# A change to a kernel

A Trainium2 kernel in raw Bass. Each change is traced through the code before it is run; then its result is given, and at the end why.

## The inputs

From the reference program:

~~~python
D_MODEL = 1024
BATCH = 1
SEQ = 256
DEPTH = 2
N_META = 16
N_MIXERS = 2
N_A_LAYERS = (DEPTH + 1) // 2
N_B_LAYERS = DEPTH // 2
DA_HEADS = 8
DA_HEAD_DIM = D_MODEL // (2 * DA_HEADS)
DA_V_DIM = 2 * DA_HEAD_DIM
Q_BLOCK = 128
SUBLN_EPS = 1e-5
RW_HEAD_DIM = 64
RW_HEADS = D_MODEL // RW_HEAD_DIM
RW_DECAY_LORA = 64
RW_AAA_LORA = 64
RW_GATE_LORA = 160
RW_N_MIX = 6
RW_LNX_EPS = 64e-5
D_FF = 2816
N_EXPERTS = 8
TOP_K = 2
D_FF_EXPERT = 3584
LN_EPS = 1e-5
DEEPNORM_ALPHA = (2.0 * DEPTH) ** 0.25
DEEPNORM_BETA = (8.0 * DEPTH) ** -0.25
N_HEADS = 8
HEAD_DIM = 128
ATTN_WIDTH = N_HEADS * HEAD_DIM
IDX_HEADS = 16
IDX_DIM = 64
TOPK_MAX = 256
D_RNN = 1408
RNN_BLOCKS = 16
RNN_BLOCK_DIM = D_RNN // RNN_BLOCKS
CONV_WIDTH = 4
LRU_C = 8.0
ROPE_THETA = 10000.0
NORM_EPS = 1e-6
SPLIT_SIZES = (ATTN_WIDTH, ATTN_WIDTH, ATTN_WIDTH, ATTN_WIDTH,
               IDX_HEADS * IDX_DIM, IDX_DIM, IDX_HEADS,
               D_RNN, D_RNN, D_MODEL, D_MODEL)
N_IN = sum(SPLIT_SIZES)
def setup_inputs(seed=0):
    out = dict(first_inputs(seed))
    for name, value in second_inputs(seed + 1).items():
        if name != "x":
            out[name + "_2"] = value
    return out
def setup_inputs(seed=0):
    import zlib
    import numpy as np
    out = dict(_drawn_inputs(seed))
    spreads = {}
    factors = {'attn_lam_q1': 3.078,
     'attn_lam_k2': 6.847,
     'attn_subln_g': 3.672,
     'rw_a0': 3.207,
     'rw_k_k': 4.384,
     'rw_lnx_g': 4.879,
     'rw_lnx_b': 3.946,
     'moe_b_router': 3.097,
     'norm_g_2': 3.511,
     'conv_b_2': 3.013,
     'b_rg_2': 8.0,
     'b_ig_2': 8.0,
     'final_g_2': 2.776}
    for name, (base, spread) in spreads.items():
        noise = np.random.default_rng([zlib.crc32(name.encode()), seed]).standard_normal(out[name].shape)
        drawn = base * np.exp(spread * noise) if base else spread * noise
        out[name] = __import__('jax').numpy.asarray(drawn.astype(out[name].dtype))
    for name, factor in factors.items():
        out[name] = (out[name] * factor).astype(out[name].dtype)
    return out
~~~

## The kernel

This version passes the check below. Parts that the changes do not touch are left out, as marked.

~~~python
import concourse.bass as bass
from concourse import mybir
from collections import Counter
import numpy as np
F32 = mybir.dt.float32
I32 = mybir.dt.int32
F32R = mybir.dt.float32r
ALU = mybir.AluOpType
ACT = mybir.ActivationFunctionType
AX = mybir.AxisListType.X
MUL, ADD, SUB, MAX = ALU.mult, ALU.add, ALU.subtract, ALU.max
D = 1024
KC = 8
NMETA = 16
SEQ = 256
T = NMETA + SEQ
# ... lines 17 to 23 left out
CAP = 96
# ... lines 25 to 27 left out
FE = 3584
NE = 8
# ... lines 30 to 44 left out
SIGNALS = {event: name for name, events in {
# ... lines 46 to 57 left out
    "route": "logits top_logit odds mk count flag ht rank rows",
# ... lines 59 to 66 left out
    "moe": "picks xe gate_row rank_row scattered gate up yt y_hi y_lo slots dense_in dense_out",
    "moe_mm": "row_mm xe_mm scattered_mm turn_mm slots_mm dense_mm dense_out_mm"}.items() for event in events.split()}
class Engine:
# ... lines 70 to 73 left out
    def sig(self, event, *key, sem=None, by=1):
        s = sem or f"{SIGNALS.get(event, event)}{self.side}_{self.name}"
        self.count[s] += by
        self.last = self.counted[(event, *key)] = (s, self.count[s])
        return self.sem(s), by
    def own(self):
        return self.sig("order", self.name, self.side, self.count[f"order{self.side}_{self.name}"])
    def also(self, event, *key):
        self.counted[(event, *key)] = self.last
    def wait_ge(self, token):
        if token is None or self.passed.get(token[0], 0) >= token[1]:
            return
        self.passed[token[0]] = token[1]
        self.e.wait_ge(self.sem(token[0]), token[1])
    def at(self, event, *key):
        if not self.known:
            return None
        return self.known[(event, *key)]
class Stream:
    def __init__(self, name, slots, parts):
        self.name, self.slots, self.parts = name, slots, parts
        self.loads, self.pieces, self.of = [], [], {}
    def add(self, key, pairs, views=()):
        m = len(self.loads)
        self.of[key] = m
# ... lines 99 to 110 left out
        before = m - len(self.slots)
# ... lines 112 to 123 left out
def build(nc, A, out, known=None, stages=99):
# ... lines 125 to 143 left out
    H = tile3("H", KC, T)
    flag = tile("flag", 1, I32)
    RAW_AT = top[0]
    RAW = [tile(f"raw{i}", 2048) for i in range(NRAW)]
    PARTS_AT = top[0]
    PARTS = [(tile(f"wh{i}", D, F32R), tile(f"wl{i}", D, F32R)) for i in range(NPART)]
    ARENA = top[0]
    PS = nc.alloc_psum_tensor("PS", [128, 8, 512], F32)
# ... lines 152 to 160 left out
    def bank(event, *key, b=None):
        if b is None:
            b = turn[0] % 8
            turn[0] += 1
        before, holder[b] = holder.get(b), (event, *key)
        bank_of[(event, *key)] = b
        return b, before
# ... lines 168 to 246 left out
    def project_unit(pe, st, event, i, m, X, Tn, x_event=None, b=None):
        n, (wh, wl) = piece(pe, st)
        b, before = bank(event, i, b=b)
# ... lines 250 to 256 left out
        pe.also(event + ".mm", i)
    def contract_pe(pe, st, event, nf, X, Tn, x_event=None, banks=None, layer=None):
        def key(i):
            return i if layer is None else (layer, i)
        for half in range(2):
            bs = []
            for j in range(4):
                bs.append(bank(event, key(4 * half + j), b=banks[j] if banks else None))
            for g0 in range(0, nf, 2):
                n, (wh, wl) = piece(pe, st)
                g1 = min(g0 + 2, nf)
                for f in range(g0, g1):
                    if x_event:
                        pe.wait_ge(pe.at(*x_event, f))
                    for j in range(4):
# ... lines 272 to 276 left out
                        if f == nf - 1 and j < 3:
                            t.then_inc(*pe.sig("contracted", st.name, n, j))
                            pe.also(event + ".mm", key(4 * half + j))
                t.then_inc(*used(pe, st, n))
                if g1 == nf:
                    pe.also(event + ".mm", key(4 * half + 3))
# ... lines 283 to 287 left out
    def norm_pe(pe, key, after, Tn=T):
        for what, X, ev in (("sum", H, after), ("var", LNQ, ("ln_sq", key))):
            b, before = bank("ln_" + what, key)
# ... lines 291 to 296 left out
    def norm_act(act, key):
        act.wait_ge(act.at("ln_sum", key))
        act.e.activation(flat(LNQ), flat(H), ACT.Square).then_inc(*act.sig("ln_sq", key))
        act.wait_ge(act.at("ln_var", key))
        act.e.activation(LNS, LNS, ACT.Sqrt).then_inc(*act.sig("ln_root", key))
    def norm_dve(dve, key, gi):
# ... lines 303 to 305 left out
        e.scalar_tensor_tensor(H, bc(ps("ln_sum", key), [128, KC, T], 1), -1.0 / D, H, MUL, ADD).then_inc(
# ... lines 307 to 312 left out
        e.tensor_tensor(H, H, bc(LNR, [128, KC, T], 1), MUL).then_inc(*dve.own())
        dve.wait_ge(dve.last)
        for k in range(KC):
            e.tensor_scalar(H[:, k, :], H[:, k, :], par("ln_g", gi * 8 + k), par("ln_b", gi * 8 + k), MUL, ADD).then_inc(
# ... lines 317 to 326 left out
    def residual_dve(dve, event, i):
        dve.wait_ge(dve.at(event + ".mm", i))
        dve.e.scalar_tensor_tensor(H[:, i, :], H[:, i, :], ALPHA, ps(event, i), MUL, ADD).then_inc(*dve.sig(event, i))
# ... lines 330 to 343 left out
    def attention_pe(pe):
# ... lines 345 to 349 left out
        for u in range(4):
            bs = [bank("v", u, i) for i in range(3)]
# ... lines 352 to 362 left out
            pe.also("v_mm", u, 2)
        def scores(n):
            h, i = ITEMS[n]
            q0, qn = QT[i]
            for c in range(2):
                b, before = bank("scores", n, c, b=(n % 2) * 2 + c)
# ... lines 369 to 372 left out
        def turned(n):
            h, i = ITEMS[n]
            q0, qn = QT[i]
            b, before = bank("turned", n, b=4 + n % 2)
# ... lines 377 to 381 left out
        def values(h):
            b, before = bank("attn_v", h, b=6 + h % 2)
# ... lines 384 to 398 left out
        b, before = bank("subln")
# ... lines 400 to 405 left out
        for h in range(8):
            b, before = bank("subln_o", h)
# ... lines 408 to 413 left out
    def attention_act(act):
        e = act.e
        act.wait_ge(act.at("h_in"))
        split_act(act, "attn", H, at_xs[0])
# ... lines 418 to 468 left out
    def attention_dve(dve):
# ... lines 470 to 473 left out
        split_dve(dve, "attn", H, *at_xs)
# ... lines 475 to 496 left out
        def first(n):
# ... lines 498 to 507 left out
            dve.also("scores", n, 1)
# ... lines 509 to 570 left out
    def ffn_act(act):
        e = act.e
        split_act(act, "ffn", H, ff_x[0], ("h", 0))
# ... lines 574 to 588 left out
    def ffn_dve(dve):
        e = dve.e
        split_dve(dve, "ffn", H, *ff_x)
# ... lines 592 to 637 left out
    def scan_tile(name, cols, at=None):
# ... lines 639 to 643 left out
    def heads3(name, n, at=None):
# ... lines 645 to 716 left out
    def rwkv_pe(pe):
# ... lines 718 to 728 left out
        def lora(key, i):
            m = SA.of[key]
# ... lines 731 to 733 left out
            b, before = bank("lora_h", key)
# ... lines 735 to 740 left out
            for f in range(KC):
                for n in range(2):
                    b, before = bank("lora", key, f, n)
# ... lines 744 to 747 left out
            pe.also("direct", "A", m)
        lora("w_lora", 3)
        lora("a_lora", 4)
        b, before = bank("k_norm")
# ... lines 752 to 756 left out
        m = SA.of["g1"]
        gv = cols_view(160)(SA.slot(m))
        pe.wait_ge(pe.at("raw", "A", m))
        for j, w in enumerate([128, 32]):
            b, before = bank("gate_h", j)
# ... lines 762 to 766 left out
        pe.also("direct", "A", m)
        pe.wait_ge(pe.at("k_norm_r"))
        for f in range(KC):
            b, before = bank("k_spread", f)
# ... lines 771 to 776 left out
        def take(event, *key, b=None):
            b, before = bank(event, *key, b=b)
# ... lines 779 to 792 left out
        def forward(w):
# ... lines 794 to 796 left out
            for b in range(4):
                take("forward.bank", w, b, b=4 + b)
# ... lines 799 to 921 left out
        b, before = bank("y_var")
# ... lines 923 to 927 left out
        m = SA.of["g2"]
        slot = SA.slot(m)
        pe.wait_ge(pe.at("y_var_r"))
        for f in range(KC):
            b, before = bank("y_norm", f)
# ... lines 933 to 935 left out
            b, before = bank("y_gate", f)
# ... lines 937 to 940 left out
        pe.also("direct", "A", m)
# ... lines 942 to 1072 left out
    def rwkv_dve(dve):
        e = dve.e
        def mix(i, k):
            X = MIXED[i][:, k, :]
            e.scalar_tensor_tensor(X, rw_e[:, k, 1:T + 1], par("mu", 48 + i * 8 + k), H[:, k, :], MUL, SUB).then_inc(*dve.own())
# ... lines 1078 to 1095 left out
        e.tensor_tensor(rw_e[:, :, 1:T], H[:, :, 0:T - 1], H[:, :, 1:T], SUB)
        e.tensor_scalar(rw_e[:, :, 0:1], H[:, :, 0:1], -1.0, None, MUL)
        e.tensor_copy(rw_e[:, :, T:T + 1], H[:, :, T - 1:T]).then_inc(*dve.sig("shifted"))
# ... lines 1099 to 1181 left out
        dve.also("state", 1)
# ... lines 1183 to 1192 left out
        def forward(w):
# ... lines 1194 to 1203 left out
            for b in range(4):
                dve.also("forward.bank", w, b)
# ... lines 1206 to 1218 left out
        def level(g, l, part):
# ... lines 1220 to 1224 left out
            elif l:
# ... lines 1226 to 1229 left out
                dve.also(nm, g, 1)
# ... lines 1231 to 1279 left out
        for f in range(KC):
# ... lines 1281 to 1288 left out
            dve.also("y_out", f)
# ... lines 1290 to 1315 left out
    EARLY = [m_tile(f"early{n}", o, 2048) for n, o in enumerate(EARLY_AT)]
    LATE = [m_tile(f"late{n}", PARTS_AT + n * 8192, 2048) for n in range(NPART)]
    SM = Stream("M", EARLY + RAW + LATE, PARTS)
    NF = FE // 128
    NG = NF // 4
# ... lines 1321 to 1328 left out
    cn, gs = tile("cn", 9), tile("gs", NE)
    YT = tile("YT", D * CAP // 128)
    PG = [tile(f"PG{n}", T, F32R) for n in range(2)]
    tri, iota_r, iota_p = mcst[:, 0:96], mcst[:, 96:96 + CAP], mcst[:, 192:193]
    top[0] = u_at(6)
    Ht = tile3("Ht", 3, D)
    P1 = tile("P1", 3 * NE * CAP).rearrange("p (i e r) -> p i e r", i=3, e=NE)
    xe = [tile3(f"xe{n}", KC, CAP) for n in range(2)]
    mt = [tile(f"mt{n}", 4 * CAP) for n in range(2)]
    assert top[0] <= u_at(10)
    top[0] = u_at(0)
    mh = tile3("mh", NF, CAP)
# ... lines 1341 to 1343 left out
    dh = tile3("dh", NF, T)
# ... lines 1345 to 1347 left out
    def pair_view(slot):
        return slot.rearrange("p (j k n) -> p j k n", j=2, k=KC)
    def row_view(slot):
        return slot.rearrange("p (c n) -> p c n", c=16)
    for e_ in range(NE):
        for g in range(NG):
            for j in range(2):
                for x in range(2):
                    SM.add(("in", e_, 2 * g + x, j), [(lambda sl: sl, A["moe_in"][e_, 2 * g + x, j])])
        for n in range(KC * NF // 16):
            SM.add(("out", e_, n), [(lambda sl: sl, A["moe_out"][e_, n])])
    def load_moe(sp):
# ... lines 1360 to 1362 left out
        elif m == len(EARLY):
            sp.wait_ge(sp.at("direct", "A", SA.of["router"]))
        load(sp, SM)
    def moe_load(pe, m):
        pe.wait_ge(pe.at("raw", "M", m))
        return SM.slot(m)
    def moe_used(pe, m):
        return pe.sig("direct", "M", m, sem="direct_M")
    def sides(x, dense, sparse):
        x.wait_ge(x.at("flag"))
        f = x.e.value_load(flag[0:1, 0:1])
        seen, loads = dict(x.passed), x.count["direct_M"]
        with x.e.If(f != 0):
            x.side = "d"
            dense(x)
        x.passed, x.count["direct_M"] = dict(seen), loads
        with x.e.Else():
            x.side = "s"
            sparse(x)
        x.passed, x.side = seen, ""
    def rows_pe(pe, what, e_, src):
        b, before = bank(what, pe.side, e_)
        if before:
            pe.wait_ge(pe.at(*before))
        pe.wait_ge(pe.at("rows", 2, 1))
        pe.e.matmul(PS[:, b, 0:T], ident[0:NE, e_:e_ + 1].to_broadcast([NE, 128]), src[0:NE, :], start=True,
                    stop=True).then_inc(*pe.sig("row_mm", pe.side, what, e_))
    def moe_pe(pe):
        e = pe.e
        m = SA.of["router"]
        wr = cols_view(NE)(SA.slot(m))
        pe.wait_ge(pe.at("raw", "A", m))
        b, before = bank("logits")
        pe.wait_ge(pe.at(*before))
        for i, (q0, qn) in enumerate(QT):
            for kc in range(KC):
                pe.wait_ge(pe.at("h", 2, kc))
                t = e.matmul(PS[0:qn, b, i * NE:(i + 1) * NE], H[:, kc, q0:q0 + qn], wr[:, kc, :], start=kc == 0,
                             stop=kc == KC - 1)
        t.then_inc(*pe.sig("logits_mm"))
        pe.also("direct", "A", m)
        for i, (q0, qn) in enumerate(QT):
            for hf in range(2):
                b, before = bank("ht", i, hf)
                pe.wait_ge(pe.at(*before))
                for f in range(4):
                    t = e.transpose(PS[0:qn, b, f * 128:(f + 1) * 128], H[:, 4 * hf + f, q0:q0 + qn], ident)
                t.then_inc(*pe.sig("ht_mm", i, hf))
        b, before = bank("count")
        pe.wait_ge(pe.at(*before))
        for i, (q0, qn) in enumerate(QT):
            pe.wait_ge(pe.at("mk", i))
            t = e.matmul(PS[:, b, 0:8], ones[0:qn, :], mk[i][0:qn], start=i == 0, stop=i == 2)
        t.then_inc(*pe.sig("count_mm"))
        pe.wait_ge(pe.at("c_moe"))
        for i, (q0, qn) in enumerate(QT):
            b, before = bank("rank", i)
            pe.wait_ge(pe.at(*before))
            for j in range(i + 1):
                jn = QT[j][1]
                t = e.matmul(PS[0:qn, b, 0:8], tri[0:jn, 0:qn] if j == i else ones[0:jn, 0:qn], mk[j][0:jn], start=j == 0,
                             stop=j == i)
            t.then_inc(*pe.sig("rank_mm", i))
        for i, (q0, qn) in enumerate(QT):
            for x, src in enumerate((rk[i], sc[i][:, 56:64])):
                b, before = bank("rows", i, x)
                pe.wait_ge(pe.at(*before))
                pe.wait_ge(pe.at("gate", i) if x else pe.at("rank", i))
                e.transpose(PS[0:NE, b, 0:qn], src[0:qn], ident[0:qn, 0:qn]).then_inc(*pe.sig("rows_mm", i, x))
        at_branch = turn[0], dict(holder)
        def sparse(pe):
            turn[0] = at_branch[0]
            holder.update(at_branch[1])
            sparse_pe(pe)
        sides(pe, dense_pe, sparse)
        for b in range(8):
            holder[b] = ("moe_sum", 0)
        norm_pe(pe, 3, ("moe_sum", KC - 1))
    def dense_pe(pe):
        e = pe.e
        for e_ in range(NE):
            rows_pe(pe, "gate_row", e_, gt)
        for e_ in range(NE):
            for g in range(NF // 2):
                for j in range(2):
                    m = SM.of["in", e_, g, j]
                    w = pair_view(moe_load(pe, m))
                    for x in range(2):
                        b, before = bank("dense_in", e_, 2 * g + x, j)
                        pe.wait_ge(pe.at(*before))
                        for k in range(KC):
                            t = e.matmul(PS[:, b, 0:T], w[:, x, k, :], H[:, k, :], start=k == 0, stop=k == KC - 1)
                        if x == 0:
                            t.then_inc(*pe.sig("dense_mm", e_, 2 * g, j))
                    t.then_inc(*moe_used(pe, m))
                    pe.also("dense_mm", e_, 2 * g + 1, j)
            for i in range(KC):
                b, before = bank("dense_out", e_, i)
                pe.wait_ge(pe.at(*before))
                for f in range(NF):
                    c = i * NF + f
                    m = SM.of["out", e_, c // 16]
                    w = row_view(moe_load(pe, m))
                    if i == 0:
                        pe.wait_ge(pe.at("dense_in", e_, f, 1))
                    t = e.matmul(PS[:, b, 0:T], w[:, c % 16, :], dh[:, f, :], start=f == 0, stop=f == NF - 1)
                    if c % 16 == 15:
                        t.then_inc(*moe_used(pe, m))
                    elif f == NF - 1:
                        t.then_inc(*pe.sig("dense_out_mm", e_, i))
                if (c + 1) % 16 == 0:
                    pe.also("dense_out_mm", e_, i)
    def dense_act(act):
        for e_ in range(NE):
            for f in range(NF):
                act.wait_ge(act.at("dense_mm", e_, f, 0))
                if e_ or f:
                    act.wait_ge(act.at("dense_in", *((e_, f - 1) if f else (e_ - 1, NF - 1)), 1))
                act.e.activation(dt_, ps("dense_in", e_, f, 0), ACT.Silu).then_inc(*act.sig("dense_in", e_, f, 0))
    def dense_dve(dve):
        e = dve.e
        for e_ in range(NE):
            dve.wait_ge(dve.at("row_mm", "d", "gate_row", e_))
            e.tensor_copy(GB[:, e_, :], ps("gate_row", "d", e_)).then_inc(*dve.sig("gate_row", "d", e_))
        dve.wait_ge(dve.last)
        for e_ in range(NE):
            if e_:
                dve.wait_ge(dve.at("dense_out_mm", e_ - 1, KC - 1))
            for f in range(NF):
                dve.wait_ge(dve.at("dense_mm", e_, f, 1))
                dve.wait_ge(dve.at("dense_in", e_, f, 0))
                e.tensor_tensor(dh[:, f, :], dt_, ps("dense_in", e_, f, 1), MUL).then_inc(*dve.sig("dense_in", e_, f, 1))
            for i in range(KC):
                dve.wait_ge(dve.at("dense_out_mm", e_, i))
                x = acc[:, i, :] if e_ == 0 else ds_
                dve.wait_ge(dve.last)
                e.tensor_tensor(x, GB[:, e_, :], ps("dense_out", e_, i), MUL).then_inc(
                    *dve.sig("dense_out", e_, i))
                if e_:
                    dve.wait_ge(dve.last)
                    e.tensor_tensor(acc[:, i, :], acc[:, i, :], ds_, ADD).then_inc(*dve.own())
        dve.wait_ge(dve.last)
    def sparse_order(x, gather, project, down, turn, scatter):
        gather(x, 0)
        for e_ in range(NE):
            project(x, e_, 0)
            if e_:
                turn(x, e_ - 1, 1)
            project(x, e_, 1)
            if e_:
                scatter(x, e_ - 1)
            for g in range(2, NG):
                project(x, e_, g)
            down(x, e_, range(0, 2))
            if e_ + 1 < NE:
                gather(x, e_ + 1)
            down(x, e_, range(2, 6))
            turn(x, e_, 0)
            down(x, e_, range(6, 8))
        turn(x, NE - 1, 1)
        scatter(x, NE - 1)
    def sparse_pe(pe):
        e = pe.e
        def take(event, *key):
            b, before = bank(event, *key)
            pe.wait_ge(pe.at(*before))
            return b
        def gather(pe, e_):
            pe.wait_ge(pe.at("picks"))
            for hf in range(2):
                pe.wait_ge(pe.at("ht", 2, 1))
                b = take("xe", e_, hf)
                for k in range(4):
                    f = 4 * hf + k
                    for i, (q0, qn) in enumerate(QT):
                        t = e.matmul(PS[:, b, k * CAP:(k + 1) * CAP], Ht[0:qn, i, f * 128:(f + 1) * 128], P1[0:qn, i, e_, :],
                                     start=i == 0, stop=i == 2)
                t.then_inc(*pe.sig("xe_mm", e_, hf))
            rows_pe(pe, "rank_row", e_, rt)
            if e_ == 0:
                b = take("slots")
                for x in range(NE):
                    for i, (q0, qn) in enumerate(QT):
                        t = e.matmul(PS[0:CAP, b, x:x + 1], P1[0:qn, i, x, :], sc[i][0:qn, 56 + x:57 + x], start=i == 0,
                                     stop=i == 2)
                t.then_inc(*pe.sig("slots_mm"))
        def project(pe, e_, g):
            for j, what in enumerate(("gate", "up")):
                pe.wait_ge(pe.at("xe", e_, 1))
                b = take(what, "s", e_, g)
                for x in range(2):
                    m = SM.of["in", e_, 2 * g + x, j]
                    w = pair_view(moe_load(pe, m))
                    for y in range(2):
                        o = (2 * x + y) * CAP
                        for k in range(KC):
                            t = e.matmul(PS[:, b, o:o + CAP], w[:, y, k, :], xe[e_ % 2][:, k, :], start=k == 0, stop=k == KC - 1)
                    t.then_inc(*moe_used(pe, m))
                pe.also(what + ".mm", "s", e_, g)
        def down(pe, e_, rows):
            for i in rows:
                if i % 4 == 0:
                    take("yt", e_, i // 4)
                o = i % 4 * CAP
                for f in range(NF):
                    c = i * NF + f
                    m = SM.of["out", e_, c // 16]
                    w = row_view(moe_load(pe, m))
                    pe.wait_ge(pe.at("up", "s", e_, f // 4))
                    t = e.matmul(PS[:, bank_of["yt", e_, i // 4], o:o + CAP], w[:, c % 16, :], mh[:, f, :], start=f == 0,
                                 stop=f == NF - 1)
                    if c % 16 == 15:
                        t.then_inc(*moe_used(pe, m))
                if i % 4 == 3:
                    pe.also("yt.mm", e_, i // 4)
        def turn(pe, e_, half):
            pe.wait_ge(pe.at("yt", e_, half))
            b = take("y", e_, half)
            for i in range(4):
                o = (4 * half + i) * CAP
                t = e.transpose(PS[0:CAP, b, i * 128:(i + 1) * 128], YT[:, o:o + CAP], ident)
# ... lines 1584 to 1593 left out
    def sparse_act(act):
        e = act.e
        def gather(act, e_):
            for hf in range(2):
# ... lines 1598 to 1600 left out
                e.activation(flat(xe[e_ % 2][:, 4 * hf:4 * hf + 4, :]), ps("xe", e_, hf, n=4 * CAP), ACT.Copy).then_inc(
                    *act.sig("xe", e_, hf))
        def project(act, e_, g):
# ... lines 1604 to 1608 left out
            e.activation(mt[g % 2], ps("gate", "s", e_, g, n=4 * CAP), ACT.Silu).then_inc(*act.sig("gate", "s", e_, g))
        def turn(act, e_, half):
# ... lines 1611 to 1614 left out
            e.activation(Yh[0:CAP, half * 512:(half + 1) * 512], ps("y", e_, half, p=CAP, n=512), ACT.Copy,
                         scale=gs[0:CAP, e_:e_ + 1]).then_inc(*act.sig("y_hi", e_, half))
        none = lambda *x: 0
        sparse_order(act, gather, project, none, turn, none)
    def sparse_dve(dve):
        e = dve.e
        def gather(dve, e_):
# ... lines 1622 to 1625 left out
            if e_ == 0:
                dve.wait_ge(dve.at("slots_mm"))
                e.tensor_copy(gs[0:CAP], ps("slots", p=CAP, n=NE)).then_inc(*dve.sig("slots"))
        def project(dve, e_, g):
# ... lines 1630 to 1633 left out
            e.tensor_tensor(flat(mh[:, 4 * g:4 * g + 4, :]), mt[g % 2], ps("up", "s", e_, g, n=4 * CAP), MUL).then_inc(
                *dve.sig("up", "s", e_, g))
        def down(dve, e_, rows):
# ... lines 1637 to 1642 left out
            e.tensor_copy(YT[:, half * 4 * CAP:(half + 1) * 4 * CAP], ps("yt", e_, half, n=4 * CAP)).then_inc(
                *dve.sig("yt", e_, half))
        def turn(dve, e_, half):
            dve.wait_ge(dve.at("y_hi", e_, half))
            c = slice(half * 512, (half + 1) * 512)
            e.scalar_tensor_tensor(Yl[0:CAP, c], ps("y", e_, half, p=CAP, n=512), gs[0:CAP, e_:e_ + 1],
                                   Yh[0:CAP, c].bitcast(F32), MUL, SUB).then_inc(*dve.sig("y_lo", e_, half))
            dve.also("y", e_, half)
# ... lines 1651 to 1657 left out
                    e.tensor_tensor(acc[:, f, :], acc[:, f, :], ps("scattered", e_, f), ADD).then_inc(
                        *dve.sig("scattered", e_, f))
        e.memset(Yh[CAP:128].bitcast(F32), 0.0)
        e.memset(Yl[CAP:128].bitcast(F32), 0.0)
        for i, (q0, qn) in enumerate(QT):
            t = e.tensor_tensor(P1[0:qn, i], bc(iota_r[0:qn], [qn, NE, CAP], 1), bc(rk[i][0:qn], [qn, NE, CAP], 2), ALU.is_equal)
        t.then_inc(*dve.sig("picks"))
        sparse_order(dve, gather, project, down, turn, scatter)
        dve.wait_ge(dve.last)
    def moe_act(act):
        e = act.e
        for i, (q0, qn) in enumerate(QT):
            x = sc[i][0:qn]
            act.wait_ge(act.at("top_logit", i))
            e.activation(x[:, 24:32], x[:, 0:8], ACT.Exp, bias=x[:, 16:17], accum_out=x[:, 17:18]).then_inc(*act.sig("odds", i))
        for i, (q0, qn) in enumerate(QT):
            for hf in range(2):
                act.wait_ge(act.at("ht_mm", i, hf))
                e.activation(Ht[0:qn, i, hf * 512:(hf + 1) * 512], ps("ht", i, hf, p=qn, n=512), ACT.Copy).then_inc(
                    *act.sig("ht", i, hf))
        act.wait_ge(act.at("rows", 2, 1))
        sides(act, dense_act, sparse_act)
        norm_act(act, 3)
    def moe_dve(dve):
        e = dve.e
        X = [sc[i][0:qn] for i, (q0, qn) in enumerate(QT)]
        b = bank_of["logits",]
        own = [None] * 3
        dve.wait_ge(dve.at("logits_mm"))
        dve.wait_ge(dve.last)
        for i, x in enumerate(X):
            e.tensor_tensor(x[:, 0:8], PS[0:QT[i][1], b, i * NE:(i + 1) * NE], par("b_router", 0, 8, QT[i][1]), ADD).then_inc(
                *dve.sig("logits"))
            own[i] = dve.last
        for i, x in enumerate(X):
            dve.wait_ge(own[i])
            e.max(x[:, 8:16], x[:, 0:8]).then_inc(*dve.own())
            own[i] = dve.last
        for i, x in enumerate(X):
            dve.wait_ge(own[i])
            e.tensor_scalar(x[:, 16:17], x[:, 8:9], -1.0, None, MUL).then_inc(*dve.sig("top_logit", i))
        for i, x in enumerate(X):
            dve.wait_ge(dve.at("odds", i))
            e.reciprocal(x[:, 18:19], x[:, 17:18]).then_inc(*dve.own())
            own[i] = dve.last
        for i, x in enumerate(X):
            dve.wait_ge(own[i])
            e.tensor_scalar(x[:, 24:32], x[:, 24:32], x[:, 18:19], None, MUL).then_inc(*dve.own())
            own[i] = dve.last
        for i, x in enumerate(X):
            dve.wait_ge(own[i])
            e.max(x[:, 32:40], x[:, 24:32]).then_inc(*dve.own())
            own[i] = dve.last
        for i, x in enumerate(X):
            dve.wait_ge(own[i])
            e.memset(x[:, 42:48], -2.0)
            e.tensor_tensor(x[:, 19:20], x[:, 32:33], x[:, 33:34], ADD)
            e.tensor_copy(x[:, 40:42], x[:, 32:34]).then_inc(*dve.own())
            own[i] = dve.last
        for i, x in enumerate(X):
            dve.wait_ge(own[i])
            e.match_replace(x[:, 48:56], x[:, 40:48], x[:, 24:32], -1.0).then_inc(*dve.own())
            own[i] = dve.last
        for i, x in enumerate(X):
            dve.wait_ge(own[i])
            e.tensor_scalar(x[:, 40:48], x[:, 48:56], -1.0, None, ALU.is_equal).then_inc(*dve.sig("mk", i))
            own[i] = dve.last
        for i, x in enumerate(X):
            e.reciprocal(x[:, 20:21], x[:, 19:20]).then_inc(*dve.own())
            own[i] = dve.last
        for i, x in enumerate(X):
            dve.wait_ge(own[i])
            dve.wait_ge(dve.at("mk", i))
            e.tensor_scalar(x[:, 48:56], x[:, 40:48], x[:, 20:21], None, MUL).then_inc(*dve.own())
            own[i] = dve.last
        for i, x in enumerate(X):
            dve.wait_ge(own[i])
            e.tensor_tensor(x[:, 56:64], x[:, 48:56], x[:, 24:32], MUL).then_inc(*dve.sig("gate", i))
        dve.wait_ge(dve.at("count_mm"))
        e.tensor_copy(cn[:, 0:8], ps("count", n=8)).then_inc(*dve.sig("count"))
        dve.wait_ge(dve.last)
        e.tensor_reduce(cn[:, 8:9], cn[:, 0:8], AX, MAX).then_inc(*dve.own())
        dve.wait_ge(dve.last)
        e.tensor_scalar(flag, cn[:, 8:9], CAP + 0.5, None, ALU.is_gt).then_inc(*dve.sig("flag"))
        for i, (q0, qn) in enumerate(QT):
            dve.wait_ge(dve.at("rank_mm", i))
            e.scalar_tensor_tensor(rk[i][0:qn], ps("rank", i, p=qn, n=8), 1.0, mk[i][0:qn], ADD, MUL).then_inc(
                *dve.sig("rank", i))
        for i, (q0, qn) in enumerate(QT):
            for x, dst in enumerate((rt, gt)):
                dve.wait_ge(dve.at("rows_mm", i, x))
                e.tensor_copy(dst[0:NE, q0:q0 + qn], ps("rows", i, x, p=NE, n=qn)).then_inc(*dve.sig("rows", i, x))
        dve.wait_ge(dve.last)
        dve.wait_ge(dve.at("c_moe"))
        sides(dve, dense_dve, sparse_dve)
        for k in range(KC):
            e.scalar_tensor_tensor(H[:, k, :], H[:, k, :], ALPHA, acc[:, k, :], MUL, ADD).then_inc(*dve.sig("moe_sum", k))
        norm_dve(dve, 3, 3)
    X2 = H[:, :, NMETA:T]
    top[0] = ARENA
    bcst = tile("c_b2", NC_B2)
    cs = [(tile(f"cos{i}", SEQ), tile(f"sin{i}", SEQ)) for i in range(2)]
    rot = [bcst[:, 0:128], bcst[:, 128:256]]
    causal = bcst[:, 256:768].rearrange("p (a b) -> p a b", a=2)
    B_AT = top[0]
    pos, pf, ang, turns = [tile(n, SEQ) for n in ("pos", "pf", "ang", "turns")]
    top[0] = B_AT
    def both(name, a, b, dt=None):
        o = top[0]
        return (tile3(name, a, b),
                at_offset(name + "_r", o, a * b, F32R).rearrange("p (a b) -> p a b", a=a))
    hh, hl = two("b_hn", KC, SEQ)
    M = tile3("b_m", KC, SEQ)
    (q, q_r), (k_, k_r) = both("b_q", KC, SEQ), both("b_k", KC, SEQ)
    iq = GA = tile3("b_iq", KC, SEQ)
    bt1 = tile3("b_t1", KC, SEQ)
    V = flat(bt1).rearrange("p (a b) -> p a b", a=2)
    ik, iw = tile3("b_ik", 1, SEQ), tile3("b_iw", 2, 16)
    score, bias = tile3("b_score", 2, SEQ), tile3("b_bias", 2, SEQ)
    m8 = tile("b_m8", 16)
    rel = [tile(f"b_rel{n}", SEQ) for n in range(2)]
    spv = tile3("b_spv", NRB, 6).rearrange("p b a -> p (b a)").rearrange("p (a b) -> p a b", a=6)[0:RB]
    nsp = spv[:, 5, :]
    M1_AT = top[0]
    hn, rq = tile3("b_rms_x", KC, SEQ), tile3("b_rms_q", KC, SEQ)
    rr1, rr2 = tile("b_rms_r", SEQ), tile("b_rms_s", SEQ)
    top[0] = M1_AT
    XR = tile3("b_xr", NRB, SEQ + 3)
    CX_AT = top[0]
    CX = tile3("b_cx", NRB, SEQ)
    RR_AT = top[0]
    RR = tile3("b_rr", NRB, SEQ)
    II_AT = top[0]
    II = tile3("b_ii", NRB, SEQ)
    AA = flat(XR)[:, 0:NRB * SEQ].rearrange("p (a b) -> p a b", a=NRB)
    HC = flat(II)[:, 0:11 * SEQ].rearrange("p (a b) -> p a b", a=11)
    HX = [at_offset(f"b_hc{n}", o, 11 * SEQ, F32R).rearrange("p (a b) -> p a b", a=11) for n, o in ((0, CX_AT), (1, II_AT))]
    oT = [at_offset(f"b_o{n}", RR_AT + 4 * n * KC * SEQ, KC * SEQ, F32R).rearrange("p (a b) -> p a b", a=KC) for n in (0, 1)]
    XR_, GR_, CX_, RR_, II_, AA_ = [x[0:RB] for x in (XR, RR, CX, RR, II, AA)]
    MA = flat(XR)[:, 0:KC * SEQ].rearrange("p (a b) -> p a b", a=KC)
    spare_x, spare_c = flat(XR)[:, KC * SEQ:], flat(CX)[:, 11 * SEQ:]
    b_s = [spare_x[:, n * SEQ:(n + 1) * SEQ] for n in range(4)]
    b_e = [spare_x[:, (4 + n) * SEQ:(5 + n) * SEQ] for n in range(4)]
    b_x = [m8[:, 4 * n:4 * n + 4] for n in range(4)]
    b_p = [x.rearrange("p (a b) -> p a b", a=2) for x in rel]
    b_o = [flat(score)[:, n * 128:(n + 1) * 128] for n in range(4)]
    b_m = [spare_c[:, 512 + n * SEQ:512 + (n + 1) * SEQ] for n in range(2)]
    ITEMS2 = [(h, i) for h in range(8) for i in range(2)]
    SC = float(128 ** -0.5)
    top[0] = B_AT
    OUT = tile3("b_out", KC, SEQ)
    SB = Stream("B", RAW, PARTS)
    def ik_view(slot):
        return slot[:, 0:KC * 144].rearrange("p (k n) -> p k n", k=KC)
    def gate_view(slot):
        return slot[0:RB, 0:NRB * RB].rearrange("p (n d) -> p n d", n=NRB)
    for l in range(2):
        W = A["w_in_2"][l]
        projection(SB, ("iq", l), W, O_IQ, D)
        SB.add(("ik", l), [(lambda sl, c=c, n=n: ik_view(sl)[:, :, c:c + n], W[:, o:o + n].rearrange("(k p) n -> p k n", p=128))
                           for c, o, n in ((0, O_IK, 64), (64, O_IK, 80))],
               [lambda sl, k0=k0: ik_view(sl)[:, k0:k0 + 4, :] for k0 in (0, 4)])
        projection(SB, ("xr", l), W, O_XR, RB * NRB, RB)
        projection(SB, ("q", l), W, O_Q, D)
        projection(SB, ("k", l), W, O_K, D)
        for x, nm in enumerate(("w_rg_2", "w_ig_2")):
            SB.add(("gates", l, x), [(gate_view, A[nm][l].rearrange("n c d -> c n d"))])
# ... lines 1825 to 1871 left out
    def rms_pe(pe, l):
        b, before = bank("rms_sum", l)
# ... lines 1874 to 1903 left out
    def second_pe(pe, l):
# ... lines 1905 to 1908 left out
        bs = [bank(x, l) for x in ("ik", "iwt")]
# ... lines 1910 to 1918 left out
        pe.also("ik.mm", l)
        b, before = bank("iw", l)
# ... lines 1921 to 1927 left out
        def rotate(name, x, i, f0, n=2):
            b, before = bank("spun", l, name, f0)
# ... lines 1930 to 1934 left out
        def index(i, h):
            nk, p0 = 128 * (i + 1), 64 * (h % 2)
            b, before = bank("index", l, i, h)
# ... lines 1938 to 1958 left out
        for x in range(2):
            m = SB.of["gates", l, x]
            pe.wait_ge(pe.at("raw", "B", m))
            for n in range(NRB):
                b, before = bank("lru", l, x, n)
# ... lines 1964 to 1967 left out
                if n == NRB - 1:
                    pe.also("direct", "B", m)
                beside(16 + x * NRB + n)
        for u in range(4):
            bs = [bank("bv", l, u, i) for i in range(2)]
# ... lines 1973 to 1982 left out
            pe.also("bv.mm", l, u)
# ... lines 1984 to 1994 left out
        def first(n):
            h, i = ITEMS2[n]
            b, before = bank("b_scores", l, n, b=n % 2)
# ... lines 1998 to 2000 left out
        def third(n):
            h, i = ITEMS2[n]
            b, before = bank("b_turned", l, n, b=2)
# ... lines 2004 to 2009 left out
        def fourth(n):
            h, i = ITEMS2[n]
            b, before = bank("b_o", l, n, b=3)
# ... lines 2013 to 2177 left out
    def second_dve(dve, l):
# ... lines 2179 to 2365 left out
        def hc_low(f):
# ... lines 2367 to 2369 left out
            if f + 1 < 11:
                dve.also("hc_lo", l, f + 1)
# ... lines 2372 to 2426 left out
    def sync(sp):
# ... lines 2428 to 2430 left out
        e.dma_start(flat(H), A["hT"]).then_inc(*sp.sig("h_in", by=16))
# ... lines 2432 to 2434 left out
        if stages < 3:
# ... lines 2436 to 2438 left out
            e.dma_start(out, H).then_inc(*sp.sig("out_dma", by=16))
            sp.wait_ge(sp.last)
            return
        while sp.piece["A"] < SA.of["rv", 0] + NRAW:
# ... lines 2443 to 2445 left out
        while sp.piece["A"] < SA.of["g2"]:
# ... lines 2447 to 2457 left out
        if stages == 3:
            sp.wait_ge(sp.at("h", 2, KC - 1))
            e.dma_start(out, H).then_inc(*sp.sig("out_dma", by=16))
            sp.wait_ge(sp.last)
            return
        while sp.piece["M"] < len(SM.loads):
            load_moe(sp)
        if stages == 4:
            sp.wait_ge(sp.at("h", 3, KC - 1))
            e.dma_start(out, H).then_inc(*sp.sig("out_dma", by=16))
# ... lines 2468 to 2475 left out
        while sp.piece["B"] < (len(SB.loads) if stages > 6 else SB.of[("iq", 1), 0] + NRAW):
            load(sp, SB)
        if stages < 8:
            sp.wait_ge(sp.at("out", (stages - 6, KC - 1)))
            e.dma_start(out, H).then_inc(*sp.sig("out_dma", by=16))
# ... lines 2481 to 2535 left out
    at = (np.arange(128)[:, None] % 4 == np.arange(4)[None, :]).astype(f)
# ... lines 2537 to 2605 left out
~~~

## The check

Each version is built for the chip and then run in the instruction-level simulator with its race detector on. The run must end, and the outputs must be finite and agree with the reference within bounds. A version can fail by a data race, a semaphore race, a deadlock, NaN or inf, wrong values, a read of memory that it has not written, or a refusal by the build. The simulator fills memory that was never written with NaN and refuses most reads of bytes that still belong to an earlier tile. The race detector takes semaphore waits and drains, with what follows from them, as order. Queue order serves between TensorE's matmuls and transposes, except in the row-tile case below; on another engine it does not order a compute instruction's write after an earlier compute instruction's read, whatever the distance. It also counts as data races, when nothing orders them, two engines on one PSUM bank and 32-partition quadrant, reads included; two matmuls from different row tiles of one tiling mode into one bank and quadrant; and two Pool instructions in which different Q7 cores both read or both write the same 16 partitions, the cores being counted from each operand's start partition. A wait on an engine's compute instruction covers its earlier compute instructions. Most reads of SBUF or PSUM bytes last written under another tensor's name are refused, padding included.

## Change 1, to the kernel above

~~~diff
--- before.py
+++ after.py
@@ -1738,7 +1738,7 @@
         dve.wait_ge(dve.last)
         e.tensor_reduce(cn[:, 8:9], cn[:, 0:8], AX, MAX).then_inc(*dve.own())
         dve.wait_ge(dve.last)
-        e.tensor_scalar(flag, cn[:, 8:9], CAP + 0.5, None, ALU.is_gt).then_inc(*dve.sig("flag"))
+        e.tensor_scalar(flag, cn[:, 8:9], 0.5, None, ALU.is_gt).then_inc(*dve.sig("flag"))
         for i, (q0, qn) in enumerate(QT):
             dve.wait_ge(dve.at("rank_mm", i))
             e.scalar_tensor_tensor(rk[i][0:qn], ps("rank", i, p=qn, n=8), 1.0, mk[i][0:qn], ADD, MUL).then_inc(
~~~

### Trace

1. The single hunk changes `flag` from `cn[:, 8:9] > CAP + 0.5` (96.5) to `> 0.5`. It touches the value in `flag`, the same [128, 1] I32 tile, and through it the branch in `sides`. No tile, bank, semaphore increment or shape is altered at build time.

2. Value of the flag. `cn[:, 0:8]` holds the column sums of `mk`, each token marking two of eight experts. T is 272, so the counts add up to 544 and the largest is at least 68. 68 > 0.5, so the flag is always 1. PE, ACT and DVE all run `with x.e.If(f != 0)`: `dense_pe`, `dense_act`, `dense_dve`. Whether the old threshold already chose this path depends on the drawn inputs and cannot be settled here. The operands stay legal: an immediate and the same output.

3. Does dense mean different values? `x[:, 56:64]` is mask times normalised gate, transposed into `gt`. `GB[:, e_, :]` broadcasts it, and `acc` sums GB times the expert output. Unselected experts contribute zero. This is the full mixture without capacity, so the formula closes as correct.

4. DVE and ACT in dense. For e=0, f=0, ACT waits `dense_mm 0,0,0` and writes `dt_`; DVE waits `dense_in 0,0,0` and writes `dh[:, 0]`. At f=1 ACT first waits `dense_in 0,0,1`, which protects `dt_`. At e=1 DVE waits `dense_out_mm 0,7` before overwriting `dh`. `ds_` and `acc` are covered by `dve.wait_ge(dve.last)`. At the last expert, e=7, the same waits apply. These close.

5. PSUM in dense. Eight `gate_row` banks are taken, each behind its previous holder; every `dense_in` and `dense_out` bank then waits `pe.at(*before)`. The first `dense_in` tenants wait for DVE's `gate_row` copies. For g=0 four banks are used in the order (0,0), (1,0), (0,1), (1,1), and the next tenant of each comes eight takes later. No bank is reused unordered.

6. Output weights. c = i*28+f, and a load is finished at c%16 == 15. For i=3, c ends at 111, so `pe.also("dense_out_mm", ...)` names the right increment; i=7 ends at 223 likewise. For i=0, c ends at 27 and the `elif` signals. Loads per expert: 28 in, 14 out, 42 in both branches, so `direct_M` ends equal.

7. Are input weights consumed in load order? `SM.add` runs g, then j, then x: for the first group m0=(0,j0), m1=(1,j0), m2=(0,j1), m3=(1,j1). Sparse `project` also runs j then x, so `direct_M` reads 1, 2, 3, 4 after m0, m1, m2, m3. Dense runs `for g in range(NF // 2)` then j, using `SM.of["in", e_, g, j]`: m0, m2, m1, m3. There `direct_M` reaches 2 after m2, and m1 is done only at 3.

8. Which number does the loader use? `sig` stores `self.counted[("direct", "M", m)]`. `sides` traces dense first, restores `x.count["direct_M"]`, then traces sparse, so the same keys are overwritten with sparse values: m1 is recorded as 2. The body of `load` is left out; `before = m - len(self.slots)` and the key name `direct` point to a wait for the earlier tenant's recorded count.

9. Followed on dense: the DMA refilling m1's slot is released at `direct_M >= 2`. At that point PE has finished m0 and m2, and its sixteen matmuls on m1 (x=0,1, k=0..7) may still be ahead. Nothing orders the DMA write after those reads. The middle group g=3 of expert 0 has base 12: m13 is recorded as 14 but consumed at 15, the same gap. The last groups have it too, where a later tenant remains. m2, recorded as 3 and used at 2, is merely late.

10. Could this be a hang instead? PE needs m2 before m1, but m2's refill needs only the slot-reuse count, and the two are one load apart in a ring with many slots (`EARLY + RAW + LATE`). Counts never fall short, as both branches finish 42 loads per expert. No deadlock follows. The DMA may physically land late enough for values to survive, but the race detector asks for ordering.

11. Ranking: the premature slot release is met in the first dense expert whose slots are refilled, on every schedule as an unordered pair, ahead of any wrong value. The residual doubt is the unseen `load` body and whether these inputs already took dense before. The forecast is a data race between a weight DMA and TensorE reads of the same slot.

Verdict before the run: it fails with a data race (chance of passing: 34 in 100).

### Result

The version failed with a data race.

~~~text
RaceCondition: Single-core race (core 0)
WRITE(early1_182) without proper synchronization with prior op READ(early1_182) which is PE instruction #7036, but this WRITE is only synchronized with PE instructions through #7035. The current op is SDMA packets on HWDGE queue of SP (qSPDynamicHW) engines 0,1,2,3,4,5,6,7,8,9,10,11,12,13,14,15 (#96 on engine 0).
Prior Instruction I-7946 :  PE Matmult wait:S[moed_dve]>=5 out=[dt.float32@PS_set+3584:[[4096, 128], [1, 272]]] in=[dt.float32@H_51_set:[[2176, 128], [1, 272]], dt.float32@early1_182_set:[[2048, 128], [1, 128]]] start_tensor_calc=True stop_tensor_calc=False tile_size=(128, 128) tile_position=(0, 0) 
Current Instruction I-36335 :  SP DMACopy wait:S[direct_M]>=2 out=[dt.float32@early1_182_set:[[2048, 128], [1, 2048]]] in=[dt.float32@in_moe_in_set+3407872:[[2048, 128], [1, 2048]]] queue=qSPDynamicHW mode=Copy oob_is_err=True cce_op=AluOpType.bypass single_packet=False ant_dge_precooked=True  update:S[raw_M1]+=16
~~~

## Trying a fix

Steps 7 to 9 found it: `early1_182` holds m1, whose refill waits `direct_M>=2`; PE #7035 closes m2 and #7036 is m1's first matmul. `dense_pe` must consume loads in `SM.add` order; swapping the `SM.add` loops instead would misorder `project`.

~~~diff
--- before.py
+++ after.py
@@ -1444,6 +1444,7 @@
             rows_pe(pe, "gate_row", e_, gt)
         for e_ in range(NE):
-            for g in range(NF // 2):
-                for j in range(2):
+            for h in range(NF // 2):
+                for g in (h // 2 * 2, h // 2 * 2 + 1):
+                    j = h % 2
                     m = SM.of["in", e_, g, j]
                     w = pair_view(moe_load(pe, m))
~~~

The dense branch now takes m0, m1, m2, m3, so `direct_M` reaches each recorded count after the same load in both branches. Four `j == 0` banks precede four `j == 1` banks; each next tenant still comes eight takes later, and its awaited ACT or DVE instruction needs only the earlier group, so no cycle arises. Left-out tile placements could hide a second dense fault; that is the main doubt. Chance of passing: 80 in 100.

The patched version passed the check.

The run confirms that the dense branch, taken on every run under the kept threshold, passes with loads consumed in `SM.add` order; the patched version was not run on a chip. The patch cures the fault. In TensorE's order `j == 1` now comes behind four `j == 0` projections, not two. "needs only the earlier group" is false for an expert's first group: the tenants before it are `gate_row` or `dense_out`, and still no cycle arises.

## Why change 1 failed

The rule is that, in whichever branch runs, a recorded count must not be reached before the load it was recorded for has been read; reaching it later is no race. It comes from the code: `sides` traces dense and then sparse from one `direct_M` start, so sparse's counts are the ones kept. Before the change the threshold `CAP + 0.5` was the protection on these inputs: sparse evidently ran. An input with a count above 96 would have met the same fault.

A chip could be harmed too. The Trainium skill, in "Trainium Architecture — The Big Picture", states that unsynchronised concurrent access to the same memory is a real hazard. This wait passes while m1 may still be unread, so later weights can replace it.

The trace in hindsight. The forecast was right, by the right cause. Steps 7 to 9 decided it, and they hold.

Recounted: base 12 for the middle group, m13 recorded as 14 and consumed at 15; 28 + 14 = 42 loads; c = 27, 111 and 223.

Step 8 rested on the left-out body of `load`; the wait on `direct_M` in the message confirms it, which also closes that doubt in step 11. Step 2's doubt is settled by inference: since dense carried this fault and the earlier kernel passed, that kernel took sparse. Steps 3 to 6 argued that the dense branch is otherwise sound; the patched version, which runs it with the flag forced, bears that out.

To carry over. When a change makes a runtime branch run that the check had not run before, compare the order in which each branch consumes a shared stream, load by load. Equal totals at the branch end do not make intermediate counts interchangeable when the waits hold the other branch's recorded values.
